# A change to a kernel

A Trainium2 kernel in raw Bass. Each change is traced through the code before it is run; then its result is given, and at the end why.

## The inputs

From the reference program:

~~~python
D_MODEL = 1024
BATCH = 1
SEQ = 512
DEPTH = 2
CONV_WIDTH = 512
CONV_KSIZE = 3
ATTN_HEADS = 8
HEAD_DIM = 64
ATTN_WIDTH = ATTN_HEADS * HEAD_DIM
IDX_HEADS = 8
IDX_DIM = 64
INDEX_TOPK = 256
Q_BLOCK = 128
ROPE_THETA = 10000.0
POOL_WINDOWS = (2, 4, 8, 16)
POOL_GROUPS = 4
POOL_WIDTH = 512
POOL_GROUP_DIM = POOL_WIDTH // POOL_GROUPS
N_BRANCHES = 3
RMS_EPS = 1e-6
IN_SPLITS = (CONV_WIDTH, CONV_WIDTH, CONV_WIDTH, CONV_WIDTH,
             ATTN_WIDTH, ATTN_WIDTH, ATTN_WIDTH, ATTN_WIDTH,
             IDX_HEADS * IDX_DIM, IDX_DIM, IDX_HEADS,
             POOL_WIDTH, POOL_WIDTH,
             N_BRANCHES * D_MODEL)
IN_WIDTH = 4 * CONV_WIDTH + 4 * ATTN_WIDTH + IDX_HEADS * IDX_DIM + IDX_DIM + IDX_HEADS + 2 * POOL_WIDTH + N_BRANCHES * D_MODEL
GRID_W = 64
ATT_Q_HEADS = 8
ATT_KV_HEADS = 2
ATT_Q_W = ATT_Q_HEADS * HEAD_DIM
ATT_KV_W = ATT_KV_HEADS * HEAD_DIM
HY_WIDTH = 512
HY_ORDER = 2
HY_BANDS = 16
HY_EMB = 1 + 2 * HY_BANDS
HY_FFN = 64
def setup_inputs(seed=0):
    out = dict(first_inputs(seed))
    for name, value in second_inputs(seed + 1).items():
        if name != "x":
            out[name + "_2"] = value
    return out
def setup_inputs(seed=0):
    import zlib
    import numpy as np
    out = dict(_drawn_inputs(seed))
    spreads = {}
    factors = {'q_norm_g': 4.753,
     'k_norm_g': 5.339,
     'ln_mix_2': 3.471,
     'attn_qnorm_2': 8.0,
     'attn_knorm_2': 8.0,
     'hy_b1_2': 8.0,
     'hy_b2_2': 6.286,
     'hy_b3_2': 5.17,
     'hy_freq_2': 8.0,
     'gla_b_lr_2': 3.3,
     'gla_onorm_2': 7.817,
     'ln_x_2': 8.0,
     'ln_mem_2': 8.0,
     'x_qnorm_2': 8.0,
     'x_knorm_2': 8.0,
     'ln_mlp_2': 5.617}
    for name, (base, spread) in spreads.items():
        noise = np.random.default_rng([zlib.crc32(name.encode()), seed]).standard_normal(out[name].shape)
        drawn = base * np.exp(spread * noise) if base else spread * noise
        out[name] = __import__('jax').numpy.asarray(drawn.astype(out[name].dtype))
    for name, factor in factors.items():
        out[name] = (out[name] * factor).astype(out[name].dtype)
    return out
~~~

## The kernel

This version passes the check below. Parts that the changes do not touch are left out, as marked.

~~~python
import numpy as np
import concourse.bass as bass
from concourse import mybir
from contextlib import ExitStack
SEQ = 512
CUT = 512
DM = 1024
EPS = 1e-6
NEG = -1e30
GONE = -3e38
BIG = 3e38
MAGIC = 12582912.0
# ... lines 13 to 22 left out
class Signal:
    def __init__(self, sem):
        self.sem, self.n, self.at = sem, 0, {}
    def up(self, *tags):
        self.n += 1
        for t in tags:
            self.at[t] = (self.sem, self.n)
        return self.sem, 1
class Landing:
    def __init__(self, sems):
        self.sems, self.n, self.at = sems, 0, {}
    def up(self, tag):
        i = self.n % len(self.sems)
        self.at[tag] = (self.sems[i], 16 * (self.n // len(self.sems) + 1))
        self.n += 1
        return self.sems[i], 16
# ... lines 39 to 43 left out
    def wait_ge(self, sig, tag):
        if tag in sig.at:
            self.value(*sig.at[tag])
        else:
            sig.at[tag] = (None, 0)
# ... lines 49 to 58 left out
class Unit:
    def __init__(self, kind, *a, src=None, w=(), pj=False, s=False, t=False, o=False):
        self.kind, self.a, self.src, self.w = kind, a, src, list(w)
        self.pj, self.s, self.t, self.o = pj, s, t, o
        self.w0 = None
# ... lines 64 to 79 left out
def needs(u):
# ... lines 81 to 174 left out
    if k in ("tokv", "tokx"):
        l, i = a
        return [(("hy", l, 0 if k == "tokv" else 1, 3), 4.4), ((k, l, i - 2), 1.0)]
    if k == "usplit":
        l, o, i = a
# ... lines 180 to 190 stand in the diff
    if k == "uspec":
        l, o, j2 = a
# ... lines 193 to 198 stand in the diff
    if k == "hxr":
        return [(("tokx", *a, 3), 1.5), (("fsum", *a, 0), 6.0)]
    if k == "inv":
        return [(("ysplit", a[0], a[1], 1), 6.0)]
    if k == "hy" and a[1] == 2:
        return [(("inv", a[0], 0, 3), 0.0)]
    if k == "hyout":
        return [(("inv", a[0], 1, 3), 2.2), (("hy", a[0], 2, 3), 3.0)]
# ... lines 207 to 247 left out
def order_of_work(steps):
# ... lines 249 to 252 left out
    def after_norm(n, first):
        return [Unit("fac", n), first, Unit("facmm", n, pj=True)]
# ... lines 255 to 279 left out
    def block_one(l):
# ... lines 281 to 326 left out
        out = after_norm(n, first) + merged(main, sel, side)
# ... lines 328 to 332 left out
        return out + wo[:-8] + [Unit("filt0", 0, 0)] + wo[-8:]
    def filter_mlp(l):
        return [Unit("fm0", l), Unit("fm1", l, pj=True), Unit("fm2", l, pj=True)]
    def mix_second(l):
        x = 2 + 3 * l
        H = ("H", x)
        B = ("b", l)
        def hy(part, c):
            return proj("hy", l, part, c, src=H, w=[(*B, "hy", 4 * part + c)])
# ... lines 342 to 348 stand in the diff
            for j2 in range(2):
                tokens.append(Unit("uspec", l, o, j2, w=[("dft", "f", j2, l, o)]))
            tokens += [Unit("uim", l, o, j2, part) for j2 in range(2) for part in range(2)]
            tokens += [Unit("ysplit", l, o, 0), Unit("ysplit", l, o, 1)]
            for j in range(4):
                tokens.append(proj("inv", l, o, j, src=("Y", (l, o, j // 2)), w=[("dft", "i", j, l, o)]))
                if o == 0:
                    tokens.append(Unit("usplit", l, 1, j))
        tokens += [Unit("hyout", l, c, t=True) for c in range(4)] + [Unit("split", "YB", B, c) for c in range(4)]
# ... lines 358 to 364 stand in the diff
        parts = [hy(0, c) for c in range(1, 4)] + [hy(1, c) for c in range(4)] + [hy(2, c) for c in range(4)]
        gates = [proj("park", l, c, src=H, w=[("b", l, "gate", 16 + c)]) for c in range(8)]
        def qc(c):
            return [proj("q", "b", l, c, src=H, w=[(*B, "q", c)]), Unit("qss", "b", l, c, pj=True), Unit("qrope", "b", l, c)]
# ... lines 369 to 381 left out
        out += merged(tokens, filters, parts, main, gates, gated("b", l, x, 1, ("YB", B), True, False))
# ... lines 383 to 405 left out
    def memory(l):
        B = ("b", l)
# ... lines 408 to 414 left out
    def cross(l):
        x = 3 + 3 * l
        H = ("H", x)
        B = ("b", l)
# ... lines 419 to 478 left out
def program(nc, ins, place, out, steps=8):
    ctx = ExitStack()
    with ctx:
        def fixed(name, shape, dt=fp32):
            return ctx.enter_context(nc.sbuf_tensor(name, shape, dt))
# ... lines 484 to 488 left out
        def at(first, name, n, dt=fp32):
            with nc.sbuf_tensor("below_" + name, [128, max(first, 1), 512], fp32) as pad:
                if first:
                    with nc.sbuf_tensor(name, [128, n, 512], dt) as t:
                        return t
            with nc.sbuf_tensor(name, [128, n, 512], dt) as t:
                return t
        YAC, YBP = at(0, "YAC", 16, fp32r), at(16, "YBP", 8, fp32r)
        MS, COSA, SINA = at(24, "MS", 8), at(32, "COSA", 1), at(33, "SINA", 1)
        BIAS, VA4, QA, KA = at(34, "BIAS", 3), at(37, "VA4", 4), at(41, "QA", 2), at(43, "KA", 2)
        PA, PTA, RXA, GA = at(45, "PA", 4), at(49, "PTA", 8), at(57, "RXA", 4), at(62, "GA", 3)
        HR, HU, HY = at(0, "HR", 16, fp32r), at(16, "HU", 8, fp32r), at(0, "HY", 16, fp32r)
# ... lines 501 to 507 stand in the diff
        MBG = at(24, "MBG", 16)
        MSB = at(16, "MSB", 8)
        COSB, SINB, KB, VB, QB = at(24, "COSB", 1), at(25, "SINB", 1), at(26, "KB", 2), at(28, "VB", 1), at(29, "QB", 2)
        VF, RXB, PB, PTB, GB = at(35, "VF", 1), at(31, "RXB", 4), at(36, "PB", 4), at(40, "PTB", 8), at(61, "GB", 3)
        WL, LR, RST, GV = at(24, "WL", 1), at(25, "LR", 1), at(26, "RST", 1), at(27, "GV", 4)
        LG, ES, GKQ = at(31, "LG", 4), at(35, "ES", 4), at(39, "GKQ", 2)
        KI, QD, AM, SS = at(41, "KI", 2), at(43, "QD", 2), at(45, "AM", 4), at(49, "SS", 4)
        GS = at(53, "GS", 4)
        MN, MT, KM, VM = at(8, "MN", 8, fp32r), at(57, "MT", 4), at(49, "KM", 4), at(53, "VM", 4)
        MACC, KSQ = at(46, "MACC", 1), at(44, "KSQ", 2)
# ... lines 518 to 524 stand in the diff
        EPSC = fixed("EPSC", [128, 2])
        SM = fixed("SM", [128, 16, 16])
        IW = fixed("IW", [128, 32])
        banks = [ctx.enter_context(nc.psum_tensor(f"B{i}", [128, 512], fp32)) for i in range(8)]
        S0, S1, T0, T1, O = 3, 4, 5, 6, 7
# ... lines 530 to 534 left out
        def sem(name):
            return ctx.enter_context(nc.semaphore(name))
        mm_done = Signal(sem("s_mm_done"))
        act_done = Signal(sem("s_act_done"))
        dve_done = Signal(sem("s_dve_done"))
        pool_done = Signal(sem("s_pool_done"))
# ... lines 541 to 543 left out
        landed = Landing([sem(f"s_landed{i}") for i in range(40)])
        s_out = sem("s_out")
        signals = [mm_done, act_done, dve_done, pool_done, hi_done, lo_done, landed] + raw_in
# ... lines 547 to 579 left out
        def halves(t, i):
            return t[:, 2 * i, :], t[:, 2 * i + 1, :]
# ... lines 582 to 668 left out
        def tensor(e):
# ... lines 670 to 721 left out
            for u in plan:
# ... lines 723 to 834 left out
                    x.then_inc(*mm_done.up((k, *a)))
                elif k == "filt":
                    l, o, tq, d = a
                    b = take((S0, S1)[d], dve_done, ("fbank", *a))
# ... lines 839 to 850 stand in the diff
                    b = take_pj(u) if u.pj else take((T0, T1, O)[i], act_done, (k, *a))
                    f0 = 0 if k == "tokv" else 4
                    w.wait_ge(dve_done, ("hy", l, f0 // 4, 3))
                    turn(b, [FM[:, f0 + c, token_slice(i)] for c in range(4)], 4, (k, *a))
                elif k in ("fspec", "uspec"):
                    l, o, j2 = a
                    w.wait_ge(*rest_ready(u.w0))
                    hi, lo = split_weights(u.w0)
                    for q, bank in enumerate((S0, S1, O, T0)):
                        b = take(bank, act_done if q == 2 or k == "uspec" and q == 0 else dve_done, ("half", q, k, *a))
                        for i in range(2):
                            tq = 2 * (q % 2) + i
                            r, tag = (4 * (q // 2) + tq, ("flo", l, o, tq, q // 2)) if k == "fspec" else (tq, ("ulo", l, o, tq))
                            w.wait_ge(dve_done, tag)
                            x = mm3(b[:, :], (hi[:, 2 * q + i, :], lo[:, 2 * q + i, :]), halves(HR if k == "fspec" else HU, r),
# ... lines 866 to 912 left out
                elif k == "gout":
# ... lines 914 to 916 left out
                    w.wait_ge(pool_done, ("gmask", l, hp, hh))
# ... lines 918 to 982 left out
        def scalar(e):
            w = Waits(e)
            def next_halves(i):
# ... lines 986 to 991 left out
                e.activation(WSP[:, i % NSP, 0, 0:n * cols], WRAW[:, i % NRAW, 0:n * cols], ACT.Copy).then_inc(*hi_done.up(i))
# ... lines 993 to 995 left out
            def square_and_copy(u, sq, o, g, n, *tags):
                e.activation(sq, pj(u)[:, 0:n], ACT.Square).then_inc(*act_done.up(tags[0]))
                e.activation(o, pj(u)[:, 0:n], ACT.Copy, scale=g).then_inc(*act_done.up(("pj", u.pj), tags[1]))
# ... lines 999 to 1004 left out
            for u in plan:
# ... lines 1006 to 1011 left out
                if k == "nadd":
# ... lines 1013 to 1015 left out
                    e.activation(H[:, c, 0, :], x, ACT.Copy, scale=par(NORMS[n], c)).then_inc(*act_done.up(("hi", "H", n, c)))
# ... lines 1017 to 1063 left out
                elif k == "split":
# ... lines 1065 to 1067 left out
                    e.activation(pair_of(name, key, c)[0], src, ACT.Copy).then_inc(*act_done.up(("hi", name, key, c)))
                elif k == "bsplit":
                    l, c = a
                    w.wait_ge(mm_done, ("pv", "b", l, c))
                    e.activation(pair_of("YA", ("b", l), c)[0], banks[O][:, :], ACT.Copy).then_inc(
                        *act_done.up(("hi", "YA", ("b", l), c)))
                elif k == "iwrope":
                    l = a[0]
                    w.wait_ge(dve_done, ("rope", "a", l, "ik", 0))
                    e.activation(KA[64:128, 1, :], KA[0:64, 1, :], ACT.Copy).then_inc(*act_done.up(("ikdup", l)))
                elif k == "krope" and a[0] == "b":
                    l = a[1]
                    w.wait_ge(dve_done, ("rope", "b", l, "k", 0))
                    e.activation(KB[64:128, 1, :], KB[0:64, 0, :], ACT.Copy).then_inc(*act_done.up(("kdup", l)))
# ... lines 1082 to 1088 left out
                elif k in ("vtok", "gvtok") and a[1] == 3:
# ... lines 1090 to 1094 left out
                    for i, b in enumerate((S0, S1, T0, T1)):
                        e.activation(V[:, i, :], banks[b][:, :], ACT.Copy, scale=SM[:, n % 2, i:i + 1]).then_inc(
                            *act_done.up(("tok", k, l, i)))
                elif k == "vturn":
                    w.wait_ge(mm_done, (k, *a))
                    e.activation(VB[:, 0, :], banks[T0][:, :], ACT.Copy).then_inc(*act_done.up((k, *a)))
# ... lines 1101 to 1123 left out
                elif k == "sc":
# ... lines 1125 to 1131 left out
                    for hh in range(2):
                        p = (PA if ab == "a" else PB)[:, 2 * (i % 2) + hh, 0:n]
                        s = p if ab == "a" else banks[(S0, S1)[hh]][:, :]
                        e.activation(p, s, ACT.Exp, bias=m[:, 2 + hh:3 + hh], scale=SM[:, 4 + c % 2, 2 * i + hh:2 * i + hh + 1],
                                     accum_out=m[:, 4 + hh:5 + hh]).then_inc(*act_done.up(("exp", ab, l, c, i, hh)))
                elif k == "nrm" and a[0] == "a":
# ... lines 1138 to 1140 left out
                    for hh in range(2):
                        p = (PA if ab == "a" else PB)[:, 2 * (i % 2) + hh, 0:n]
                        e.activation(p, p, ACT.Copy, scale=SM[:, 6 + i, 6 + hh:7 + hh]).then_inc(
                            *act_done.up(("nrm", ab, l, c, i, hh)))
                elif k == "tr":
# ... lines 1146 to 1151 left out
                    e.activation(PT[:, 4:4 + nk, 128 * i:128 * i + 128],
                                 banks[T1][:, 0:128 * nk].rearrange("p (k q) -> p k q", q=128), ACT.Copy).then_inc(
                        *act_done.up(("pt", ab, l, c, i, 1)))
                elif k in ("fm1", "fm2"):
                    l, h = a[0], int(k[2])
                    w.wait_ge(dve_done, ("angle", l, h))
                    o = FMT[0:64, 2, :] if h == 1 else HID[0:64, 0, :]
                    e.activation(o, FMT[0:64, 4, :], ACT.Sin).then_inc(*act_done.up(("sin", l, h)))
# ... lines 1160 to 1173 stand in the diff
                    if k == "tokx":
                        if l == i == 0:
                            for c in range(4, 8):
                                w.wait_ge(landed, ("xs", 2, c))
                    b = pj(u) if u.pj else banks[(T0, T1, O)[i]]
                    e.activation((HV if k == "tokv" else HX)[:, i, :], b[:, :], ACT.Copy).then_inc(
                        *act_done.up((k, *a), *([("pj", u.pj)] if u.pj else [])))
                elif k == "usplit":
                    l, o, i = a
                    w.wait_ge(*u_ready(l, o, i))
                    e.activation(halves(HU, i)[0], HV[:, i, :], ACT.Copy).then_inc(*act_done.up(("uhi", l, o, i)))
                elif k in ("fspec", "uspec"):
                    l, o, j2 = a
# ... lines 1187 to 1189 left out
                    for h, b in enumerate((S0, O)):
# ... lines 1191 to 1193 left out
                        e.activation(spectrum(k, o, j2)[1 + 2 * h], banks[b][:, :], ACT.Copy).then_inc(
                            *act_done.up(("half", 2 * h, k, *a)))
                elif k == "ysplit":
                    l, o, j2 = a
                    for side, i, t in y_parts(o, j2):
                        w.wait_ge(dve_done, ("ysum", l, o, side, i))
                        e.activation(halves(HY, 4 * side + i)[0], t, ACT.Copy).then_inc(*act_done.up(("yhi", l, o, side, i)))
                elif k == "gfront":
# ... lines 1202 to 1204 left out
                    e.activation(es, lg, ACT.Abs).then_inc(*act_done.up(("gabs", *a)))
# ... lines 1206 to 1225 left out
                elif k == "gturn":
                    l, hp = a
                    w.wait_ge(mm_done, ("gturn", l, hp, 0))
                    e.activation(ES[:, 2 * hp, :], banks[T0][:, :], ACT.Copy).then_inc(*act_done.up(("kd", l, hp, 0)))
                elif k == "gout":
# ... lines 1231 to 1234 left out
                    e.activation(GS[:, hh, :], banks[O][:, :], ACT.Square).then_inc(*act_done.up(("gsq", *a)))
# ... lines 1236 to 1252 left out
                elif k == "msplit":
                    l, j = a
                    w.wait_ge(dve_done, ("mn", l, j))
                    e.activation(halves(MN, j)[0], MT[:, j, :], ACT.Copy).then_inc(*act_done.up(("mhi", l, j)))
# ... lines 1257 to 1272 left out
                elif k == "xv" and a[2] == 3:
                    l, half, j = a
                    w.wait_ge(mm_done, (k, *a))
                    for i, b in enumerate((T0, T1)):
                        e.activation(VM[:, 2 * i + half, :], banks[b][:, :], ACT.Copy).then_inc(*act_done.up(("xvout", l, half, i)))
# ... lines 1278 to 1301 left out
                elif k == "xtr":
# ... lines 1303 to 1306 left out
                    e.activation(XPT[:, 2 * (hd % 2) + 1, :], banks[T1][:, :], ACT.Copy).then_inc(*act_done.up(("xpt", l, hd, 1)))
        def gpsimd(e):
# ... lines 1309 to 1322 left out
            for u in plan:
                k, a = u.kind, u.a
                if own[-1] != pool_done.n:
                    w.value(pool_done.sem, own[-1])
                    own.append(pool_done.n)
                for g in range(len(u.w)):
                    next_rest(u.w0 + g + NSP - 1)
                if k == "cc":
# ... lines 1331 to 1333 left out
                    e.tensor_tensor(t, t, RN[:, :], ALU.mult).then_inc(*pool_done.up(("cc", l, c)))
                elif k == "cx":
# ... lines 1336 to 1338 left out
                    e.tensor_tensor(t, t, RN[:, :], ALU.mult).then_inc(*pool_done.up(("cx", l, c)))
                elif k == "pu":
# ... lines 1341 to 1345 left out
                    for r in range(g + 1):
                        o = MS[:, 2 + r % 2, :]
                        if r:
                            w.wait_ge(pool_done, ("win", l, g, r - 1))
                        e.tensor_tensor(o[:, s:512], src[:, s:512], src[:, 0:512 - s], ALU.add).then_inc(
# ... lines 1351 to 1370 stand in the diff
                    for j in range(4):
                        w.wait_ge(act_done, ("tokx", l, j))
                        e.tensor_tensor(HX[:, j, :], HX[:, j, :], FACC[:, 0, :], ALU.mult).then_inc(*pool_done.up((k, l, j)))
                elif k == "uim":
                    l, o, j2, part = a
                    s = (l, o, j2)
# ... lines 1377 to 1383 stand in the diff
                        e.tensor_tensor(t4, U[3], F[3], ALU.mult).then_inc(*pool_done.up(("m1", *s)))
                        w.wait_ge(pool_done, ("m1", *s))
                        e.tensor_tensor(t3, t3, t4, ALU.subtract).then_inc(*pool_done.up(("re1", *s)))
                    else:
                        w.wait_ge(pool_done, ("re1", *s))
                        e.tensor_tensor(F[1], U[3], F[1], ALU.mult).then_inc(*pool_done.up(("m2", *s)))
                        e.tensor_tensor(F[3], U[1], F[3], ALU.mult).then_inc(*pool_done.up(("m3", *s)))
                        w.wait_ge(pool_done, ("m3", *s))
                        e.tensor_tensor(F[3], F[3], F[1], ALU.add).then_inc(*pool_done.up(("im1", *s)))
                elif k == "ginside":
                    l, hp, hh = a
                    for d in range(2):
# ... lines 1396 to 1398 left out
                        e.tensor_tensor(x, x, mk, ALU.mult).then_inc(*pool_done.up(("gm", l, hp, hh, d)))
                    w.wait_ge(pool_done, ("gm", l, hp, hh, 1))
                    e.tensor_tensor(AM[:, 2 * hh, :], AM[:, 2 * hh, :], AM[:, 2 * hh + 1, :], ALU.add).then_inc(
                        *pool_done.up(("gmask", l, hp, hh)))
                elif k == "w1":
# ... lines 1404 to 1406 left out
                    e.tensor_tensor(t, t, t, ALU.mult).then_inc(*pool_done.up((k, *a)))
        def vector(e):
# ... lines 1409 to 1415 left out
            def rest(hi, lo, src, *tags):
                e.tensor_tensor(lo, src, hi.bitcast(fp32), ALU.subtract).then_inc(*dve_done.up(*tags))
            def rope(ab, l, what, c):
# ... lines 1419 to 1430 left out
                e.tensor_tensor(o, o, x, ALU.add).then_inc(*dve_done.up(("turned" if what == "k" else "rope", *t)))
            def short_conv(src, ready, o, w3, mid, *tags):
                w.wait_ge(dve_done, ready)
                e.tensor_scalar(o, src, w3[mid], None, ALU.mult).then_inc(*dve_done.up(("conv", *ready)))
                taps = [j for j in range(3) if j != mid]
                for n, j in enumerate(taps):
# ... lines 1437 to 1439 left out
                    e.scalar_tensor_tensor(o[:, a], src[:, b], w3[j], o[:, a], ALU.mult, ALU.add).then_inc(
                        *dve_done.up(*([("conv1", *ready)] if n == 0 else tags)))
            def sine(l, h, b, fr):
                n, x = FMT[0:64, 3, :], FMT[0:64, 4, :]
                bank = banks[bank_of["fm1" if h == 1 else "fm2", l]][0:64, :]
                e.tensor_scalar(x, bank, b, fr, ALU.add, ALU.mult).then_inc(*dve_done.up(("pj", fm_pj[l, h]), ("s0", l, h)))
                w.wait_ge(dve_done, ("s0", l, h))
                e.tensor_scalar(n, x, 1.0 / (2 * np.pi), MAGIC, ALU.mult, ALU.add).then_inc(*dve_done.up(("s1", l, h)))
                w.wait_ge(dve_done, ("s1", l, h))
                e.tensor_scalar(n, n, MAGIC, None, ALU.subtract).then_inc(*dve_done.up(("s2", l, h)))
# ... lines 1450 to 1453 left out
                for i, c in enumerate((c1, c2, c3)):
                    w.wait_ge(dve_done, ("s2", l, h) if i == 0 else ("s3", l, h, i - 1))
                    e.scalar_tensor_tensor(x, n, -c, x, ALU.mult, ALU.add).then_inc(*dve_done.up(("s3", l, h, i)))
# ... lines 1457 to 1471 left out
            for u in plan:
# ... lines 1473 to 1478 left out
                if k == "nadd":
# ... lines 1480 to 1483 left out
                    e.scalar_tensor_tensor(H[:, c, 1, :], x, par(NORMS[n], c), H[:, c, 0, :].bitcast(fp32), ALU.mult,
                                           ALU.subtract).then_inc(*dve_done.up(("lo", "H", n, c)))
                    w.wait_ge(act_done, ("nsq", n, c))
                    if c:
                        if c > 1:
                            w.wait_ge(dve_done, ("acc", n, c - 1))
                        e.tensor_tensor(ACC[:, :], ACC[:, :], squares(n)[:, c % 2, :], ALU.add).then_inc(*dve_done.up(("acc", n, c)))
# ... lines 1491 to 1505 left out
                elif k == "cx":
                    l, c = a
                    z = pj(u)[:, :]
                    w.wait_ge(pool_done, ("cc", l, c))
# ... lines 1510 to 1515 left out
                elif k == "cb":
# ... lines 1517 to 1519 left out
                    w.wait_ge(pool_done, ("cx", l, c))
# ... lines 1521 to 1542 left out
                elif k == "pp":
# ... lines 1544 to 1548 left out
                    w.wait_ge(pool_done, ("win", l, g, g))
                    e.scalar_tensor_tensor(p, src, 1.0 / (2 << g), uu, ALU.mult, ALU.subtract).then_inc(*dve_done.up(("pp0", l, g)))
# ... lines 1551 to 1554 left out
                    e.tensor_tensor(p[:, 0:16], p[:, 0:16], uu[:, 0:16], ALU.subtract).then_inc(*dve_done.up((k, *a)))
# ... lines 1556 to 1572 left out
                elif k == "ikw":
                    w.wait_ge(mm_done, (k, *a))
                    e.tensor_scalar(IW[:, :], banks[T0][:, 0:32], 8.0 ** -0.5, None, ALU.mult).then_inc(*dve_done.up((k, *a)))
# ... lines 1576 to 1596 left out
                elif k == "sel":
# ... lines 1598 to 1600 left out
                    if r == 0:
                        w.wait_ge(dve_done, ("score", l, 8 + i, 1))
                        e.tensor_tensor(z[:, 128 * i:n], z[:, 128 * i:n], causal, ALU.add).then_inc(*dve_done.up(("m", l, i, -1)))
# ... lines 1604 to 1669 left out
                elif k == "tr":
# ... lines 1671 to 1676 left out
                    e.tensor_copy(PT[:, 0:nk, 128 * i:128 * i + 128],
                                  banks[T0][:, 0:128 * nk].rearrange("p (k q) -> p k q", q=128)).then_inc(
                        *dve_done.up(("pt", ab, l, c, i, 0)))
                elif k == "atty":
# ... lines 1681 to 1683 left out
                    e.tensor_tensor(banks[O][:, :], banks[O][:, :], GA[:, 2, :], ALU.mult).then_inc(*dve_done.up((k, *a)))
                elif k == "by":
# ... lines 1686 to 1697 left out
                    b = banks[(S0, S1)[c % 2]][:, :] if last else pj(u)[:, :]
                    e.tensor_tensor(b, b, sg, ALU.mult).then_inc(*dve_done.up(("by0", ab, l, br, c)))
                    w.wait_ge(dve_done, ("by0", ab, l, br, c))
                    if last:
                        e.tensor_tensor(b, b, part, ALU.add).then_inc(*dve_done.up(("m", ab, l, c)))
                    else:
                        e.tensor_tensor(part, b, part, ALU.add).then_inc(*dve_done.up(("pj", u.pj), ("by", ab, l, br, c)))
                elif k == "wo":
# ... lines 1706 to 1709 left out
                    e.tensor_tensor(xl, pj(u)[:, :], xl, ALU.add).then_inc(*dve_done.up(("pj", u.pj), ("x", x + 1, c)))
                elif k == "fm0":
# ... lines 1712 to 1714 left out
                    e.memset(HID[64:65, 0, :], 1.0).then_inc(*dve_done.up(("hidone", l)))
                elif k in ("fm1", "fm2"):
                    l, h = a[0], int(k[2])
                    w.wait_ge(mm_done, (k, *a))
# ... lines 1719 to 1748 stand in the diff
                    w.wait_ge(mm_done, (k, *a))
                    w.wait_ge(landed, ("skip", l, o))
                    e.scalar_tensor_tensor(s, pj(u)[:, :], EPS, s, ALU.add, ALU.mult).then_inc(*dve_done.up(("skip", l, o)))
                    e.tensor_scalar(f, pj(u)[:, :], EPS, 512.0, ALU.add, ALU.mult).then_inc(*dve_done.up(("pj", u.pj), ("rn0", l, o)))
                    w.wait_ge(dve_done, ("rn0", l, o))
                    e.reciprocal(f, f).then_inc(*dve_done.up(("rn", l, o)))
                elif k == "hy":
# ... lines 1756 to 1760 left out
                elif k == "usplit":
# ... lines 1762 to 1764 left out
                    rest(*halves(HU, i), HV[:, i, :], ("ulo", l, o, i))
                elif k in ("fspec", "uspec"):
                    l, o, j2 = a
                    X, F = spectrum(k, o, j2), spectrum("fspec", o, j2)
                    for h, b in enumerate((S1, T0)):
                        odd = banks[b][:, :]
                        if k == "fspec" and h == 0:
                            w.wait_ge(mm_done, ("half", 0, k, *a))
                            w.wait_ge(dve_done, ("skip", l, o))
                            e.tensor_tensor(X[1], banks[S0][:, :], SKB[o][:, 0, :], ALU.add).then_inc(*dve_done.up(("half", 0, k, *a)))
                            w.wait_ge(dve_done, ("half", 0, k, *a))
                        else:
                            w.wait_ge(act_done, ("half", 2 * h, k, *a))
                        w.wait_ge(mm_done, ("half", 2 * h + 1, k, *a))
                        e.tensor_tensor(X[2 * h], X[2 * h + 1], odd, ALU.add).then_inc(*dve_done.up(("whole", h, k, *a)))
                        w.wait_ge(dve_done, ("whole", h, k, *a))
                        p, q = (X[1], odd) if h == 0 else (odd, X[3])
# ... lines 1782 to 1788 stand in the diff
                    e.tensor_tensor(t2, X[2], F[2], ALU.mult).then_inc(*dve_done.up(("p1", *a)))
                    w.wait_ge(dve_done, ("p0", *a))
                    e.tensor_tensor(F[0], X[2], F[0], ALU.mult).then_inc(*dve_done.up(("p2", *a)))
                    w.wait_ge(dve_done, ("p1", *a))
                    e.tensor_tensor(F[2], X[0], F[2], ALU.mult).then_inc(*dve_done.up(("p3", *a)))
                    e.tensor_tensor(t1, t1, t2, ALU.subtract).then_inc(*dve_done.up(("re0", *a)))
                    w.wait_ge(dve_done, ("p3", *a))
                    e.tensor_tensor(F[2], F[2], F[0], ALU.add).then_inc(*dve_done.up(("im0", *a)))
                elif k == "ysplit":
                    l, o, j2 = a
                    F, T = spectrum("fspec", o, j2), terms(j2)
                    parts = y_parts(o, j2)
                    for h, (p, q, ready) in enumerate(((T[0], T[2], "re"), (F[2], F[3], "im"))):
                        w.wait_ge(dve_done, (ready + "0", *a))
                        w.wait_ge(pool_done, (ready + "1", *a))
                        (s1, i1, d), (s0, i0, _) = parts[2 * h:2 * h + 2]
                        e.tensor_tensor(d, p, q, ALU.subtract).then_inc(*dve_done.up(("ysum", l, o, s1, i1)))
                        w.wait_ge(dve_done, ("ysum", l, o, s1, i1))
                        e.tensor_tensor(p, p, q, ALU.add).then_inc(*dve_done.up(("ysum", l, o, s0, i0)))
                    for side, i, t in parts:
                        w.wait_ge(act_done, ("yhi", l, o, side, i))
                        rest(*halves(HY, 4 * side + i), t, ("ylo", l, o, side, i))
                elif k == "inv":
                    l, o, j = a
                    w.wait_ge(mm_done, (k, *a))
                    if o == 0:
                        w.wait_ge(pool_done, ("hxr", l, j))
                    e.tensor_tensor(HV[:, j, :], pj(u)[:, :], FACC[:, 1, :] if o else HX[:, j, :], ALU.mult).then_inc(
                        *dve_done.up(("pj", u.pj), ("hyv", *a)))
                elif k == "hyout":
# ... lines 1819 to 1821 left out
                    w.wait_ge(dve_done, ("hy", l, 2, c))
                    e.tensor_tensor(xp, banks[(T0, T1)[c % 2]][:, :].rearrange("p (e n) -> p e n", e=2), xp, ALU.mult).then_inc(
# ... lines 1824 to 1832 left out
                elif k == "gfront":
# ... lines 1834 to 1836 left out
                    e.tensor_scalar(lg, pj(u)[:, :], par(f"glab{l}", 2 * d + hp), None, ALU.add).then_inc(
                        *dve_done.up(("pj", u.pj), ("logit", *a)))
                elif k == "gscan":
# ... lines 1840 to 1846 left out
                    for d in range(2):
# ... lines 1848 to 1850 left out
                        e.tensor_tensor(lg, lg, B, ALU.subtract).then_inc(*dve_done.up(("glog", l, hp, d)))
                    for d in range(2):
# ... lines 1853 to 1855 left out
                        e.tensor_tensor_scan(dst, RST[:, 0, :], src, 0.0, ALU.mult, ALU.add).then_inc(*dve_done.up(("scan", l, hp, d)))
# ... lines 1857 to 1864 left out
                elif k == "gexp":
# ... lines 1866 to 1870 left out
                    e.tensor_tensor(lg.rearrange("p (n c) -> p n c", c=64), last.to_broadcast([128, 8, 64]), B3,
                                    ALU.subtract).then_inc(*dve_done.up(("gdiff", *a)))
# ... lines 1873 to 1880 left out
                elif k == "gturn":
# ... lines 1882 to 1884 left out
                    e.tensor_copy(ES[:, 2 * hp + 1, :], banks[T1][:, :]).then_inc(*dve_done.up(("kd", l, hp, 1)))
                elif k == "ginside":
                    l, hp, hh = a
                    for d in range(2):
# ... lines 1889 to 1891 left out
                        e.tensor_scalar(AM[:, 2 * hh + d, :], banks[(T0, T1)[d]][:, :], BIG, -BIG, ALU.min, ALU.max).then_inc(
# ... lines 1893 to 1910 left out
                elif k == "gy":
# ... lines 1912 to 1916 left out
                    e.scalar_tensor_tensor(y, banks[O][:, :], par(f"onorm{l}"), y, ALU.mult, ALU.mult).then_inc(*dve_done.up(("gy0", *a)))
# ... lines 1918 to 1920 left out
                elif k == "msq":
                    l = a[0]
                    for j in range(1, 4):
# ... lines 1924 to 1926 left out
                        e.tensor_tensor(MACC[:, 0, :], MACC[:, 0, :], KSQ[:, j % 2, :], ALU.add).then_inc(*dve_done.up(("macc", l, j)))
# ... lines 1928 to 1958 left out
                elif k == "xsc":
# ... lines 1960 to 1963 left out
                    for h in range(2):
                        w.wait_ge(mm_done, ("xsc", l, hd, h))
                        e.reduce_max(m[:, 2 * h:2 * h + 2], banks[(S0, S1)[h]][:, :].rearrange("p (i m) -> p i m", m=256), AX.X).then_inc(
# ... lines 1967 to 1980 left out
                elif k == "xtr":
# ... lines 1982 to 1985 left out
                    e.tensor_copy(XPT[:, 2 * (hd % 2), :], banks[T0][:, :]).then_inc(*dve_done.up(("xpt", l, hd, 0)))
# ... lines 1987 to 1991 left out
                elif k == "w2":
# ... lines 1993 to 1997 left out
                    e.tensor_tensor(XN[:, c, :], pj(u)[:, :], XN[:, c, :], ALU.add).then_inc(
# ... lines 1999 to 2224 left out
def layout(x):
# ... lines 2226 to 2232 left out
    def add(arr, key, w):
# ... lines 2234 to 2339 left out
    w3 = np.concatenate([x["hy_w3_2"], x["hy_b3_2"][:, None, :]], 1)
# ... lines 2341 to 2357 left out
~~~

## The check

Each version is built for the chip and then run in the instruction-level simulator with its race detector on. The run must end, and the outputs must be finite and agree with the reference within bounds. A version can fail by a data race, a semaphore race, a deadlock, NaN or inf, wrong values, a read of memory that it has not written, or a refusal by the build. The simulator fills memory that was never written with NaN and refuses most reads of bytes that still belong to an earlier tile. The race detector takes semaphore waits and drains, with what follows from them, as order. Queue order serves between TensorE's matmuls and transposes, except in the row-tile case below; on another engine it does not order a compute instruction's write after an earlier compute instruction's read, whatever the distance. It also counts as data races, when nothing orders them, two engines on one PSUM bank and 32-partition quadrant, reads included; two matmuls from different row tiles of one tiling mode into one bank and quadrant; and two Pool instructions in which different Q7 cores both read or both write the same 16 partitions, the cores being counted from each operand's start partition. A wait on an engine's compute instruction covers its earlier compute instructions. Most reads of SBUF or PSUM bytes last written under another tensor's name are refused, padding included.

## Change 1, to the kernel above

~~~diff
--- before.py
+++ after.py
@@ -180,11 +180,11 @@
         return [(("inv", l, 0, i), 1.2) if o else (("tokv", l, i), 1.4)]
     if k == "filt":
         l, o, tq, d = a
-        return [(("filt", l, o, tq, 0), 0.0) if d else (("fsplit", l, o, tq - 1), 3.0)] + ([(("filt0", l, 1), 4.0)] if o else [])
+        return [(("filt", l, o, tq, 0), 0.0) if d else (("fsplit", l, o, tq - 1), 3.0)] + ([(("w3s", l, 1), 1.6)] if o else [])
     if k == "fsplit":
         return [(("filt", *a, 1), 2.6)] + ([(("fspec", a[0], 0, 1), 0.0)] if a[1] else [])
     if k == "fsum":
-        return [(("fsplit", *a, 3), 8.0)]
+        return [(("fabs", *a, 3), 6.0)]
     if k == "fspec":
         l, o, j2 = a
         return [(("fsum", l, o), 1.6)] + ([(("tokx", l, 3), 0.5)] if o else [])
@@ -193,6 +193,12 @@
         return [(("usplit", l, o, 3), 2.5)] + ([] if o else [(("fspec", l, 1, 1), 5.0)])
     if k == "ysplit":
         return [(("uim", *a, 1), 4.5)]
+    if k == "park":
+        return [(("uspec", a[0], int(a[1] >= 5), 1), 0.0)]
+    if k == "fabs":
+        return [(("fsplit", *a), 3.0)]
+    if k == "w3s":
+        return [(("filt0", *a), 4.0)]
     if k == "uim":
         l, o, j2, part = a
         return [(("uspec", l, o, j2), 4.0), (("uim", l, o, j2, 0) if part else ("uim", l, o, 0, 1), 4.5)][:1 + part + j2]
@@ -342,7 +348,7 @@
         def filt(o):
             return [[Unit("filt", l, o, tq, 0, s=True), Unit("filt", l, o, tq, 1, s=True)] for tq in range(4)]
         f0, f1 = filt(0), filt(1)
-        out = f0[0] + after_norm(x, hy(0, 0))
+        out = [Unit("w3s", l, 0)] + f0[0] + after_norm(x, hy(0, 0))
         tokens = [Unit("tokv", l, i, t=i < 3, pj=i == 3) for i in range(4)] + [Unit("usplit", l, 0, i) for i in range(4)]
         tokens += [Unit("tokx", l, i, t=i < 3, pj=i == 3) for i in range(4)] + [Unit("hxr", l)]
         for o in range(2):
@@ -358,7 +364,8 @@
         filters = []
         for o, f in enumerate((f0, f1)):
             for c in range(4):
-                filters += (f[c] if o or c else []) + [Unit("fsplit", l, o, c)]
+                filters += [Unit("w3s", l, 1)] if o and c == 0 else []
+                filters += (f[c] if o or c else []) + [Unit("fsplit", l, o, c), Unit("fabs", l, o, c)]
             if o == 0:
                 filters.append(Unit("filt0", l, 1))
             filters += [Unit("fsum", l, o, pj=True)] + [Unit("fspec", l, o, j2, w=[("dft", "f", j2, l, o)]) for j2 in range(2)]
@@ -501,7 +508,7 @@
         FM, HV, HX = at(24, "FM", 8), at(40, "HV", 4), at(44, "HX", 4)
         FS = at(32, "FS0", 8), at(24, "FS1", 8)
         SKB, FACC, HYT, W3 = (at(48, "SK0", 1), at(64, "SK1", 1)), at(49, "FACC", 2), at(51, "HYT", 2), at(53, "W3", 2)
-        HID, WIN, FT, FP = at(55, "HID", 1), at(56, "WIN", 2), at(58, "FT", 4), at(62, "FP", 2)
+        HID, WIN, FT, W3S = at(55, "HID", 1), at(56, "WIN", 2), at(58, "FT", 4), at(62, "W3S", 2)
         US, TS = (at(53, "US0", 4), at(61, "US1", 4)), at(57, "TS", 4)
         FMT = at(50, "FMT", 5)
         YBC, YAB, MB = at(0, "YBC", 8, fp32r), at(8, "YAB", 8, fp32r), at(24, "MB", 16, fp32r)
@@ -518,7 +525,7 @@
         YX, XQ, XSQ, XP, XPT = at(8, "YX", 16, fp32r), at(24, "XQ", 4), at(28, "XSQ", 4), at(32, "XP", 8), at(40, "XPT", 4)
         YM, XN, MR = at(0, "YM", 32, fp32r), at(32, "XN", 8), at(40, "MR", 4)
         XLS = {0: PA, 1: PA, 2: at(40, "XLB", 4), 3: at(60, "XLC", 4)}
-        SQA, SQB, SQC, SQD = at(49, "SQA", 2), at(62, "SQB", 2), at(44, "SQC", 2), at(47, "SQD", 2)
+        SQA, SQB, SQC, SQD = at(49, "SQA", 2), at(59, "SQB", 2), at(44, "SQC", 2), at(47, "SQD", 2)
         fixed("ARENA", [128, ARENA, 512])
         CST = fixed("CST", [128, 6, 128])
         PAR = fixed("PAR", [128, PB_COLS])
@@ -839,12 +846,15 @@
                     w.wait_ge(landed, ("w3", l, o, d))
                     w.wait_ge(act_done, ("sin", l, 2))
                     w.wait_ge(dve_done, ("hidone", l))
-                    e.matmul(b[:, :], HID[0:65, 0, 128 * tq:128 * tq + 128], W3[0:65, d, :], start=True,
-                             stop=True).then_inc(*mm_done.up((k, *a)))
+                    w.wait_ge(dve_done, ("w3s", l, o))
+                    x = e.matmul(b[:, :], HID[0:65, 0, 128 * tq:128 * tq + 128], W3S[0:65, d, :], start=True, stop=True)
+                    if tq == 0:
+                        x = e.matmul(b[0:1, :], HID[0:65, 0, 0:1], W3[0:65, 0, :], start=True, stop=True)
+                    x.then_inc(*mm_done.up((k, *a)))
                 elif k == "fsum":
                     l, o = a
                     b = take_pj(u)
-                    w.wait_ge(pool_done, ("facc", l, o, 3, 1))
+                    w.wait_ge(pool_done, ("facc", l, o, 3))
                     e.matmul(b[:, :], ones, FACC[:, o, :], start=True, stop=True).then_inc(*mm_done.up((k, *a)))
                 elif k in ("tokv", "tokx"):
                     l, i = a
@@ -1160,14 +1170,15 @@
                 elif k == "fsplit":
                     l, o, tq = a
                     for d in range(2):
-                        w.wait_ge(*((dve_done, ("fs", l, o, tq)) if d == 0 else (pool_done, ("fd", l, o, tq))))
-                        e.activation(halves(HR, 4 * d + tq)[0], FP[:, d, :], ACT.Copy).then_inc(*act_done.up(("fhi", l, o, tq, d)))
+                        w.wait_ge(dve_done, ("f", l, o, tq, d))
+                        e.activation(halves(HR, 4 * d + tq)[0], FT[:, 2 * d + tq % 2, :], ACT.Copy).then_inc(
+                            *act_done.up(("fhi", l, o, tq, d)))
+                elif k == "fabs":
+                    l, o, tq = a
                     for d in range(2):
                         f = FT[:, 2 * d + tq % 2, :]
-                        if tq == 0 and d == 0:
-                            e.activation(FACC[:, o, :], f, ACT.Abs).then_inc(*act_done.up(("fabs", l, o, tq, d)))
-                        else:
-                            e.activation(f, f, ACT.Abs).then_inc(*act_done.up(("fabs", l, o, tq, d)))
+                        w.wait_ge(dve_done, ("flo", l, o, tq, d))
+                        e.activation(f, f, ACT.Abs).then_inc(*act_done.up(("fabs", l, o, tq, d)))
                 elif k in ("tokv", "tokx"):
                     l, i = a
                     w.wait_ge(mm_done, (k, *a))
@@ -1351,20 +1362,11 @@
                             *pool_done.up(("winsum", l, g, r)))
                         e.tensor_copy(o[:, 0:s], src[:, 0:s]).then_inc(*pool_done.up(("win", l, g, r)))
                         src, s = o, 2 * s
-                elif k == "fsplit":
+                elif k == "fabs" and a[2]:
                     l, o, tq = a
-                    if tq:
-                        w.wait_ge(dve_done, ("flo", l, o, tq - 1, 1))
-                    w.wait_ge(dve_done, ("f", l, o, tq, 1))
-                    e.tensor_tensor(FP[:, 1, :], FT[:, tq % 2, :], FT[:, 2 + tq % 2, :], ALU.subtract).then_inc(
-                        *pool_done.up(("fd", l, o, tq)))
-                    for d in range(2):
-                        if tq or d:
-                            w.wait_ge(act_done, ("fabs", l, o, tq, d))
-                            if (tq, d) != (0, 1):
-                                w.wait_ge(pool_done, ("facc", l, o, tq, 0) if d else ("facc", l, o, tq - 1, 1))
-                            e.tensor_tensor(FACC[:, o, :], FACC[:, o, :], FT[:, 2 * d + tq % 2, :], ALU.add).then_inc(
-                                *pool_done.up(("facc", l, o, tq, d)))
+                    w.wait_ge(dve_done, ("fmax", *a))
+                    w.wait_ge(*((pool_done, ("facc", l, o, tq - 1)) if tq > 1 else (dve_done, ("facc", l, o, 0))))
+                    e.tensor_tensor(FACC[:, o, :], FACC[:, o, :], FT[:, tq % 2, :], ALU.add).then_inc(*pool_done.up(("facc", *a)))
                 elif k == "hxr":
                     l = a[0]
                     w.wait_ge(dve_done, ("rn", l, 0))
@@ -1377,7 +1379,10 @@
                     U, F = spectrum("uspec", o, j2), spectrum("fspec", o, j2)
                     t3, t4 = terms(j2)[2:]
                     if part == 0:
-                        w.wait_ge(pool_done, ("facc", l, 1, 3, 1) if j2 == 0 else ("im1", l, o, 0))
+                        if j2 == 0:
+                            w.wait_ge(pool_done, ("facc", l, 1, 3))
+                        else:
+                            w.wait_ge(pool_done, ("im1", l, o, 0))
                         w.wait_ge(dve_done, ("half", 1, "uspec", *s))
                         e.tensor_tensor(t3, U[1], F[1], ALU.mult).then_inc(*pool_done.up(("m0", *s)))
                         w.wait_ge(dve_done, ("half", 3, "uspec", *s))
@@ -1719,30 +1724,35 @@
                     if h == 2:
                         w.wait_ge(act_done, ("sin", l, 1))
                     sine(l, h, par(f"hb{h}{l}", 0, 64), par(f"hf{h}{l}", 0, 64))
+                elif k == "w3s":
+                    l, o = a
+                    w.wait_ge(landed, ("w3", l, o, 0))
+                    w.wait_ge(landed, ("w3", l, o, 1))
+                    if o:
+                        w.wait_ge(mm_done, ("filt", l, 0, 3, 1))
+                    e.tensor_tensor(W3S[0:65, 0, :], W3[0:65, 0, :], W3[0:65, 1, :], ALU.add)
+                    e.tensor_tensor(W3S[0:65, 1, :], W3[0:65, 0, :], W3[0:65, 1, :], ALU.subtract).then_inc(*dve_done.up((k, *a)))
                 elif k == "filt":
                     l, o, tq, d = a
-                    f = FT[:, 2 * d + tq % 2, :]
                     if tq > 1:
-                        w.wait_ge(*((pool_done, ("facc", l, o, tq - 2, d)) if (tq, d) != (2, 0) else (act_done, ("fabs", l, o, 0, 0))))
+                        w.wait_ge(act_done, ("fhi", l, o, tq - 2, d))
+                        w.wait_ge(*((pool_done, ("facc", l, o, 1)) if tq > 2 else (dve_done, ("facc", l, o, 0))))
                     w.wait_ge(landed, ("win", l, o, tq))
                     w.wait_ge(mm_done, (k, *a))
-                    e.tensor_tensor(f, banks[(S0, S1)[d]][:, :], WIN[:, tq % 2, :], ALU.mult).then_inc(
-                        *dve_done.up(("fbank", *a), ("f0" if (tq, d) == (0, 1) else "f", l, o, tq, d)))
-                    if (tq, d) == (0, 1):
-                        w.wait_ge(dve_done, ("f0", l, o, 0, 1))
-                        e.memset(f[0:1, :], 0.0).then_inc(*dve_done.up(("f", l, o, tq, d)))
-                    if d:
-                        w.wait_ge(dve_done, ("f", l, o, tq, 1))
-                        if tq:
-                            w.wait_ge(act_done, ("fhi", l, o, tq - 1, 0))
-                            w.wait_ge(dve_done, ("flo", l, o, tq - 1, 0))
-                        e.tensor_tensor(FP[:, 0, :], FT[:, tq % 2, :], f, ALU.add).then_inc(*dve_done.up(("fs", l, o, tq)))
+                    e.tensor_tensor(FT[:, 2 * d + tq % 2, :], banks[(S0, S1)[d]][:, :], WIN[:, tq % 2, :], ALU.mult).then_inc(
+                        *dve_done.up(("fbank", *a), ("f", *a)))
                 elif k == "fsplit":
                     l, o, tq = a
-                    for d in range(2):
-                        w.wait_ge(*((dve_done, ("fs", l, o, tq)) if d == 0 else (pool_done, ("fd", l, o, tq))))
+                    fs, fd = FT[:, tq % 2, :], FT[:, 2 + tq % 2, :]
+                    for d, f in enumerate((fs, fd)):
                         w.wait_ge(act_done, ("fhi", l, o, tq, d))
-                        rest(*halves(HR, 4 * d + tq), FP[:, d, :], ("flo", l, o, tq, d))
+                        rest(*halves(HR, 4 * d + tq), f, ("flo", l, o, tq, d))
+                elif k == "fabs":
+                    l, o, tq = a
+                    fs, fd = FT[:, tq % 2, :], FT[:, 2 + tq % 2, :]
+                    w.wait_ge(act_done, ("fabs", l, o, tq, 1))
+                    e.tensor_tensor(fs if tq else FACC[:, o, :], fs, fd, ALU.max).then_inc(
+                        *dve_done.up(("fmax", *a) if tq else ("facc", *a)))
                 elif k == "fsum":
                     l, o = a
                     f, s = FACC[:, o, :], SKB[o][:, 0, :]
@@ -1782,7 +1792,7 @@
                         e.tensor_tensor(X[2 * h + 1], p, q, ALU.subtract).then_inc(*dve_done.up(("half", 2 * h + 1, k, *a)))
                     if k == "fspec":
                         continue
-                    w.wait_ge(pool_done, ("facc", l, 1, 3, 1))
+                    w.wait_ge(pool_done, ("facc", l, 1, 3))
                     w.wait_ge(dve_done, ("whole", 1, k, *a))
                     t1, t2 = terms(j2)[:2]
                     e.tensor_tensor(t1, X[0], F[0], ALU.mult).then_inc(*dve_done.up(("p0", *a)))
~~~

### Trace

1. Hunks in order.
- `needs`: new timing hints for `filt`, `fsum`, `park`, `fabs`, `w3s`; these steer the order of `plan`.
- `mix_second`: `w3s(l,0)` goes before `f0[0]`, `w3s(l,1)` before `f1[0]`, and `fabs` after each `fsplit`.
- Layout: `FP` at slots 62–63 becomes `W3S`; `SQB` moves from 62–63 to 59–60.
- Tensor `filt`: main matmul reads `W3S`; for `tq == 0` a second matmul goes into `b[0:1, :]`, banks S0/S1. `fsum` waits on `("facc",l,o,3)`.
- Scalar: `fsplit` reads `FT`; new `fabs` does Abs in place on `FT`.
- Gpsimd: `fsplit` removed; `fabs` adds into `FACC` for tq 1..3; `uim` tag renamed.
- Vector: new `w3s`; `filt` shortened; `fsplit` reads `FT`; new `fabs` with `ALU.max`; `uspec` tag renamed.

2. Algebra. Old: f0 = (H·W0)·win, f1 = (H·W1)·win with row 0 of tq 0 zeroed; the split took f0+f1 and f0−f1; `FACC` summed |f0|+|f1|. New: `W3S` holds W0+W1 and W0−W1, giving fs and fd directly. The identity max(|a+b|,|a−b|) = |a|+|b| makes the `ALU.max` term equal the old one. On row 0 both banks receive H[0]·W0, so fs = fd = f0 and the max is |f0|. The values agree up to fp32 rounding.

3. The second matmul. Does `start=True` on `b[0:1, :]` damage the first result? The Trainium skill, page "PSUM — Partial Sum Buffer", states that a first matmul clears the written-bits, not the data, over the bank and written quadrants. Partitions 1..31 keep their data, and nothing accumulates afterwards. Shapes: lhsT [65,1], rhs [65,512], out [1,512]. Both operands start at partition 0 with K = 65, so the row tile is the same as in the main matmul. The increment sits on the last matmul, and matmuls complete in program order. `W3[0:65,0,:]` is read for d = 1 too; its landing is covered through `w.wait_ge(dve_done, ("w3s", l, o))`, since `w3s` waits on both landings. The reload of `W3` for o = 1 (`filt0`) lies in left-out lines; its last tensor read is now at tq 0, earlier than before.

4. `w3s` operands: two SBUF inputs from partition 0, 65 partitions, fp32, on VectorE: legal. The first `tensor_tensor` has no increment, but a wait on the second covers it. The outputs are disjoint. For o = 1, the overwrite of `W3S` follows `w.wait_ge(mm_done, ("filt", l, 0, 3, 1))`, the last reader.

5. `SQB` move. Before, `f0[0]` wrote `FP[:, 0]` (slot 62) ahead of `after_norm`, while `SQB` sat at 62–63; now `W3S` takes both slots earlier, and `SQB` sits at 59–60, which is `FT[:,1]` and `FT[:,2]`. `filt(l,0,0,1)` writes `FT[:, 2]`, slot 60. Are the last squares consumed first? With l = o = tq = 0 the vector write waits on `mm_done` only. The odd squares are read by VectorE `acc` adds, and the ordering of units by `needs` is partly left out, as are the users of `SQB` and the earlier tenants of 62–63 (`GA` 62–64 and `GB` 61–63 among them). The printed lines do not decide this. Old `FT[:,2]` is unchanged in position, so only the overlap is new.

6. `FT` slot reuse, slot = 2d + tq%2. tq 0 uses slots 0, 2; tq 1 uses 1, 3; tq 2 uses 0, 2; tq 3 uses 1, 3.
Accessors of tq 0 slots: scalar `fhi` read, vector `flo` read, scalar Abs in place, vector max read. `filt` tq 2 waits `fhi(0,d)` and `(dve_done, ("facc",l,o,0))`. The max waits `fabs(0,1)`, which covers `fabs(0,0)`, each having waited on `flo`. All four are ordered.
tq 3, d 0 writes slot 1: waits pool `facc(1)`, the last reader, itself after `fmax(1)`. d 1 writes slot 3, last read by `fmax(1)`, covered by the same chain. List order in `filters` puts `fabs(tq-2)` before `filt(tq)`, and `merged` takes it as one list.

7. In-place Abs on ScalarE after its own `fhi` read: `w.wait_ge(dve_done, ("flo",...))`, and `flo` waited on `fhi`. Closed by that chain. Vector max writes `fs` after the vector `flo` read: `fabs(tq,1)` waited `flo(tq,1)`, which covers `flo(tq,0)`. Closed.

8. Crossing from o = 0 to o = 1. `filt(l,1,0,d)` writes slots 0 and 2 with no explicit wait, as `tq > 1` is false. Last readers: pool `facc(0,2)` on slot 0, vector `fmax(0,2)` on slot 2. `filt(l,1,1,d)` follows pool `facc(0,3)` and `fmax(0,3)`. Is there a chain? Vector `fsum(l,0)` runs `w.wait_ge(mm_done, (k, *a))`; tensor `fsum` waited pool `("facc",l,0,3)`, which covers `facc(0,2)` and, through `fmax`, the vector reads. `fsum(l,0)` precedes `w3s(l,1)` and `f1[0]` in `filters`, so the vector queue has passed that wait. Ordered.

9. `FACC`. Slots 49–50. First write at tq 0 moves from ScalarE to VectorE max. For o = 1, slot 50 overlaps `FMT[:,0]`, whose use ends with the filter MLP; `filt` matmuls wait `("sin",l,2)`, and the max follows them by chain. Pool tq 1 waits vector `facc(0)`; tq 2 and 3 wait pool `facc(tq-1)`. `fsum` reads after `facc(3)`. All pool operands start at partition 0 over 128 partitions, so each core keeps its own 16. The Trainium skill, page "GPSIMD Engine Reference", warns that consecutive Pool instructions are no barrier; the explicit waits cover that.

10. Tag engines: `("facc",l,o,0)` is raised on `dve_done` and awaited there; 1..3 on `pool_done` and awaited there. `uim` and `uspec` wait pool `("facc",l,1,3)`, which exists.

11. `US[1]` at 61–64 overlaps `FT[:,3]` and `W3S`; `TS` at 57–60 overlaps `FT`; `US[0]` overlaps `W3`. `uspec(l,0)` is hinted after `fspec(l,1,1)`. Its tensor unit follows `fsum(l,1)` and all `filt` matmuls on the tensor queue, and its evacuations wait on those later matmuls, so reads of `W3S` are finished. The `terms` writes wait `facc(1,3)`.

12. Removed waits. The old pool `fsplit` waits and vector `fs` waits guarded `FP`, now gone. `HR` writes: scalar `fhi` formerly came after `fs`/`fd`, now after `("f",l,o,tq,d)`. For o = 1, TensorE's readers of `HR` are `fspec(l,0,·)` matmuls, which precede `filt(l,1,·)` on the tensor queue; `f` waits on that `filt` matmul, so the chain holds for them. Names: `FT` and `W3S` are read only after writes under the same name.

13. Deadlock: every new wait points to a unit earlier in list order. The `park` hint on `uspec` shifts gates later; `park` destinations are in left-out lines.

14. Weighing. No printed line shows a certain fault. The undecided items are the `SQB` overlap with `FT`, the first `W3S` write over earlier tenants, and the `park` reorder, any of which could show as a data race. The riskiest access decided by printed lines is the `filt(l,1,0,d)` write to `FT`, closed by vector `fsum`'s `w.wait_ge(mm_done, (k, *a))` behind `w.wait_ge(pool_done, ("facc", l, o, 3))`. The forecast is a pass, with a race as the next likely result.

Verdict before the run: it passes the check (chance of passing: 62 in 100).

### Result

The version passed the check.

## Why change 1 passed

A near version was refused by the build:

~~~text
AssertionError: tensor_tensor on nc.gpsimd: abs_max with in0 dt.float32, in1 dt.float32 and out dt.float32 has no Pool-engine datapath: with a floating-point out the Pool engine runs only pow, or add, subtract and mult on floating-point inputs (neuron-cc: NCC_IBIR766 "the Pool engine only supports pow/add/subtract/mult for float TensorTensor", or NCC_IXCG966 / NCC_IXCG083 when in0 is a 32- or 64-bit integer); use nc.vector.tensor_tensor
  line 2355, in kernel: program(nc, aps, place, out)
  line 2176, in program: @block.gpsimd
  line 2178, in _: gpsimd(e)
  line 1363, in gpsimd: e.tensor_tensor(m, fs, fd, ALU.abs_max).then_inc(*pool_done.up(("fabs", *a) if tq else ("facc", *a)))
~~~

From that version to this one (the hunks that bear on the fault; 3 others are left out):

~~~diff
--- before.py
+++ after.py
@@ -1172,4 +1174,10 @@
                         e.activation(halves(HR, 4 * d + tq)[0], FT[:, 2 * d + tq % 2, :], ACT.Copy).then_inc(
                             *act_done.up(("fhi", l, o, tq, d)))
+                elif k == "fabs":
+                    l, o, tq = a
+                    for d in range(2):
+                        f = FT[:, 2 * d + tq % 2, :]
+                        w.wait_ge(dve_done, ("flo", l, o, tq, d))
+                        e.activation(f, f, ACT.Abs).then_inc(*act_done.up(("fabs", l, o, tq, d)))
                 elif k in ("tokv", "tokx"):
                     l, i = a
@@ -1355,14 +1363,9 @@
                         e.tensor_copy(o[:, 0:s], src[:, 0:s]).then_inc(*pool_done.up(("win", l, g, r)))
                         src, s = o, 2 * s
-                elif k == "fsplit":
+                elif k == "fabs" and a[2]:
                     l, o, tq = a
-                    fs, fd = FT[:, tq % 2, :], FT[:, 2 + tq % 2, :]
-                    w.wait_ge(act_done, ("fhi", l, o, tq, 0))
-                    w.wait_ge(dve_done, ("flo", l, o, tq, 0))
-                    m = fs if tq else FACC[:, o, :]
-                    e.tensor_tensor(m, fs, fd, ALU.abs_max).then_inc(*pool_done.up(("fabs", *a) if tq else ("facc", *a)))
-                    if tq:
-                        w.wait_ge(pool_done, ("fabs", *a))
-                        e.tensor_tensor(FACC[:, o, :], FACC[:, o, :], fs, ALU.add).then_inc(*pool_done.up(("facc", *a)))
+                    w.wait_ge(dve_done, ("fmax", *a))
+                    w.wait_ge(*((pool_done, ("facc", l, o, tq - 1)) if tq > 1 else (dve_done, ("facc", l, o, 0))))
+                    e.tensor_tensor(FACC[:, o, :], FACC[:, o, :], FT[:, tq % 2, :], ALU.add).then_inc(*pool_done.up(("facc", *a)))
                 elif k == "hxr":
                     l = a[0]
@@ -1734,5 +1737,5 @@
                     if tq > 1:
                         w.wait_ge(act_done, ("fhi", l, o, tq - 2, d))
-                        w.wait_ge(pool_done, ("facc", l, o, tq - 2))
+                        w.wait_ge(*((pool_done, ("facc", l, o, 1)) if tq > 2 else (dve_done, ("facc", l, o, 0))))
                     w.wait_ge(landed, ("win", l, o, tq))
                     w.wait_ge(mm_done, (k, *a))
@@ -1745,4 +1748,10 @@
                         w.wait_ge(act_done, ("fhi", l, o, tq, d))
                         rest(*halves(HR, 4 * d + tq), f, ("flo", l, o, tq, d))
+                elif k == "fabs":
+                    l, o, tq = a
+                    fs, fd = FT[:, tq % 2, :], FT[:, 2 + tq % 2, :]
+                    w.wait_ge(act_done, ("fabs", l, o, tq, 1))
+                    e.tensor_tensor(fs if tq else FACC[:, o, :], fs, fd, ALU.max).then_inc(
+                        *dve_done.up(("fmax", *a) if tq else ("facc", *a)))
                 elif k == "fsum":
                     l, o = a
~~~

The tightest place is the new magnitude term max(|fs|, |fd|), which equals the old |f0| + |f1|. The near version formed it in one Pool instruction, `e.tensor_tensor(m, fs, fd, ALU.abs_max)`, and the build refused it. The rule comes from the message: with a floating-point out, the Pool engine runs "only pow, or add, subtract and mult".

This version splits the term over three engines: ScalarE does `e.activation(f, f, ACT.Abs)`, VectorE does `e.tensor_tensor(fs if tq else FACC[:, o, :], fs, fd, ALU.max)`, and Pool keeps only `ALU.add`, which is on the list.

The split adds in-place writes to `FT`, and waits order each. Abs follows `("flo", l, o, tq, d)`, which itself waited on `fhi`. The max follows `("fabs", l, o, tq, 1)`, and the Pool add follows `("fmax", *a)`. Because the max for tq 0 now raises `("facc", l, o, 0)` on `dve_done`, the Pool add for tq 1 and the vector `filt` for tq 2 wait on `dve_done` for it. For tq 3 the reuse of slots 1 and 3 waits on pool `("facc", l, o, 1)`. Removal of any of these waits was not run. The pass is a simulator result only.

On a chip. No chip run of this version is shown, and a pass in the simulator leaves that open.

The trace in hindsight. Steps 5, 12 and 13 each hold a false sentence, and none of these changes the verdict. Step 5 says that the vector `filt` write at tq 0 waits on `mm_done` only; it also runs `w.wait_ge(landed, ("win", l, o, tq))`. Step 12 says that the old pool `fsplit` waits guarded `FP`; its waits on `fabs` and `facc` guarded the adds of `FT` into `FACC`. Step 13 says that every new wait points to an earlier unit; the vector wait on `("fabs", l, o, tq, 1)` and the Pool wait on `("fmax", *a)` point within the same `fabs` unit. Steps 6, 7, 8 and 10 decided it: they ordered the reuse of `FT` slots 0 to 3 and matched each `facc` tag to its engine. The trace never tested the ALU operation against its engine for the `fabs` lines, the point on which the near version was refused; step 9 looked at the Pool add's waits and partitions, not at its operation. Steps 3 (the `W3` reload), 5 and 13 (`park`) rested on left-out lines; steps 6, 8 and 11 assumed that `merged` and `needs` keep list order. The pass settles, for the simulator, the doubts on `SQB` at 59–60, the first `W3S` write and the `park` reorder.

To carry over. When a change adds or moves a float `tensor_tensor` onto the Pool engine, check its ALU operation against pow, add, subtract and mult. When a step is split across engines instead, check that each tag is awaited on the signal of the engine that now raises it.
